# Two-layer trunk: state-space block, then top-64 sparse attention, with layer norms

A Trainium2 kernel in Tile, and a series of changes to it. Each change is traced through the code, then its result is given.

`Stream` walks a list of weight units: `nc.sync` loads each unit into a `raw` tile, the scalar engine and mostly the vector engine split it into `hi` and `lo` parts, and the unit's `pe` function issues its matmuls. After each unit, `run` advances every active generator by one `yield` step, starting in the unit for which `side` registered it; this fixes the order in which the scan, gate, index and head work is issued. The first layer's gated outputs go to `yg`, are projected, added to the residual and normalised into `x1T`; the second layer builds a top-64 mask `mb`, runs 32 heads into `OG`, and projects again. Large tiles share the tags `A`, `B` and `C` of the one-buffer pool `big`, and tracked reads and writes of each tile supply the waits between engines. At the last unit, `last` finishes the second layer norm in `fin` and stores eight 128 × 512 blocks to `out`.

## The inputs

The reference program's inputs, by name, type and shape:

~~~text
x: float32 [1, 256, 2048]
ssd_w_in: float32 [1, 2048, 10304]
ssd_conv_w: float32 [1, 4, 6144]
ssd_conv_b: float32 [1, 6144]
ssd_dt_bias: float32 [1, 64]
ssd_a_log: float32 [1, 64]
ssd_d_skip: float32 [1, 64]
ssd_norm_g: float32 [1, 4096]
ssd_w_out: float32 [1, 4096, 2048]
dsa_w_in: float32 [1, 2048, 4944]
dsa_q_norm_g: float32 [1, 512]
dsa_kv_norm_g: float32 [1, 256]
dsa_w_uq: float32 [1, 512, 4096]
dsa_w_uk: float32 [1, 32, 256, 128]
dsa_w_uv: float32 [1, 32, 256, 128]
dsa_w_idx_q: float32 [1, 512, 1024]
dsa_w_out: float32 [1, 4096, 2048]
ln_g: float32 [2, 2048]
ln_b: float32 [2, 2048]
~~~

## The kernel

This version passes the check below.

~~~python
import math
from contextlib import ExitStack
import concourse.bass as bass
import concourse.tile as tile
from concourse import mybir
from concourse.masks import make_identity
from concourse._compat import with_exitstack
F32 = mybir.dt.float32
F32R = mybir.dt.float32r
I32 = mybir.dt.int32
AF = mybir.ActivationFunctionType
ALU = mybir.AluOpType
PSUM = bass.MemoryType.PSUM
P = 128
T = 256
D = 2048
KT = D // P
NG = 8
NH1 = 64
NH2 = 32
NIX = 16
ALPHA = 4.0 ** 0.25
LN_EPS = 1e-5
RMS_EPS = 1e-6
ATT_SCALE = 128.0 ** -0.5
BIG = 1.5e38
GONE = -3.4e38
MAGIC = 1597463007.0
A2 = -(0.5 ** (1 / 3))
A1 = (-A2 / 2) ** (1 / 3)
A0 = -((A1 / 2) ** (1 / 3))
MAGIC1 = MAGIC + math.log2(-A0) * 2.0 ** 23 - 2.0 ** 31
PC_CONV = 0
PC_NORM = 240
PC_SKIP = 272
PC_LNG = 304
PC_LNB = 320
PC_QG = 336
PC_KVG = 340
PC_N = 342
RAW = 3
SPLIT = 4
DT_AT = 2
ON_ACT = 1
EARLY = 4
class Unit:
    def __init__(self, src, width, pe):
        self.src, self.width, self.pe = src, width, pe
class Stream:
    def __init__(self, nc, wraw, whi, wlo):
        self.nc, self.wraw, self.whi, self.wlo = nc, wraw, whi, wlo
        self.units, self.starts, self.active = [], {}, []
        self.raws, self.parts = {}, {}
        self.pos = self.ready = 0
        self.limit = 1 << 30
    def add(self, src, width, pe):
        self.units.append(Unit(src, width, pe))
        return len(self.units) - 1
    def side(self, i, gen):
        self.starts.setdefault(i, []).append(gen)
    def load(self, i):
        if i < len(self.units):
            u = self.units[i]
            r = self.wraw.tile([P, 1024], F32, tag="raw", name=f"raw{i}")
            self.nc.sync.dma_start(r[:, :u.width], u.src)
            self.raws[i] = r
    def convert(self, i, eng):
        if i < len(self.units):
            w = self.units[i].width
            r = self.raws.pop(i)
            h = self.whi.tile([P, 1024], F32R, tag="hi", name=f"hi{i}")
            l = self.wlo.tile([P, 1024], F32R, tag="lo", name=f"lo{i}")
            self.nc.scalar.activation(h[:, :w], r[:, :w], AF.Copy)
            eng.tensor_sub(l[:, :w], r[:, :w], h[:, :w].bitcast(F32))
            self.parts[i] = (h, l)
        self.load(i + RAW)
    def convert_to(self, end, eng=None):
        while self.ready < min(end, self.limit):
            self.convert(self.ready, eng or self.nc.vector)
            self.ready += 1
    def run(self, end):
        while self.pos < end:
            i = self.pos
            self.convert_to(i + SPLIT)
            self.units[i].pe(*self.parts.pop(i))
            self.active += [fn(*a) for fn, *a in self.starts.pop(i, [])]
            self.active = [g for g in self.active if next(g, self) is not self]
            self.pos += 1
    def drain(self):
        for g in self.active:
            for _ in g:
                pass
        self.active = []
@with_exitstack
def trunk_kernel(ctx: ExitStack, tc: tile.TileContext, x, xt, w1, wdt, dtp, prm, wo1,
                 wkv, wcq, wix, wg, wab, wo2, lnr, out):
    nc = tc.nc
    ctx.enter_context(tc.manual_schedule())
    cpool = ctx.enter_context(tc.tile_pool(name="cpool", bufs=1))
    big = ctx.enter_context(tc.tile_pool(name="big", bufs=1))
    wraw = ctx.enter_context(tc.tile_pool(name="wraw", bufs=RAW))
    whi = ctx.enter_context(tc.tile_pool(name="whi", bufs=SPLIT))
    wlo = ctx.enter_context(tc.tile_pool(name="wlo", bufs=SPLIT))
    dram = ctx.enter_context(tc.tile_pool(name="dram", bufs=1, space=bass.MemoryType.DRAM))
    p_acc = ctx.enter_context(tc.tile_pool(name="p_acc", bufs=3, space=PSUM))
    p_y = ctx.enter_context(tc.tile_pool(name="p_y", bufs=2, space=PSUM))
    p_m = ctx.enter_context(tc.tile_pool(name="p_m", bufs=2, space=PSUM))
    p_s = ctx.enter_context(tc.tile_pool(name="p_s", bufs=1, space=PSUM))
    st = Stream(nc, wraw, whi, wlo)
    v = nc.vector
    def acc_tile(name):
        return p_acc.tile([P, 512], F32, tag="acc", name=name)
    def y_tile(name):
        return p_y.tile([P, 512], F32, tag="y", name=name)
    def m_tile(name):
        return p_m.tile([P, 512], F32, tag="m", name=name)
    def s_tile(name):
        return p_s.tile([P, 512], F32, tag="s", name=name)
    xT = big.tile([P, KT, 2 * T], F32R, tag="A", name="xT")
    scr = big.tile([P, 8192], F32, tag="C", name="scr")
    xr = scr[:, 0:4096].rearrange("p (k t) -> p k t", k=KT)
    w_dt = scr[:, 4096:5120].rearrange("p (k c) -> p k c", k=KT)
    par = cpool.tile([P, PC_N], F32, tag="par", name="par")
    dtb = cpool.tile([NH1, 2], F32, tag="dtb", name="dtb")
    nc.gpsimd.dma_start(dtb, dtp)
    nc.gpsimd.dma_start(par, prm)
    ident = cpool.tile([P, P], F32, tag="ident", name="ident")
    make_identity(nc, ident)
    cmask = cpool.tile([P, 384], F32, tag="cmask", name="cmask")
    nc.gpsimd.memset(cmask, 1.0)
    for a, w in ((0, 256), (256, 128)):
        nc.gpsimd.affine_select(out=cmask[:, a:a + w], in_=cmask[:, a:a + w], pattern=[[1, w]],
                                compare_op=ALU.is_ge, fill=0.0, base=0, channel_multiplier=-1)
    sel = cpool.tile([P, 2, 64], F32, tag="sel", name="sel")
    nc.gpsimd.memset(sel, 0.0)
    for k in range(2):
        nc.gpsimd.memset(sel[:, k, k:k + 1], 1.0 / 512.0)
    convh = cpool.tile([P, 240], F32, tag="convh", name="convh")
    yg = [big.tile([P, KT, 2 * T], F32R, tag="B", name="yg0"), None]
    def rsqrt(pool, dst, val, n, w, tag):
        t = pool.tile([n, w], F32, tag=tag, name=tag)
        v.tensor_scalar(t.bitcast(I32), val.bitcast(I32), 1, None, op0=ALU.logical_shift_right)
        v.tensor_scalar(dst.bitcast(I32), t.bitcast(I32), -1, MAGIC, op0=ALU.mult, op1=ALU.add)
        for k in range(3):
            v.tensor_mul(t, dst, dst)
            v.scalar_tensor_tensor(t, t, -0.5, val, op0=ALU.mult, op1=ALU.mult)
            v.scalar_tensor_tensor(dst, t, 1.5, dst, op0=ALU.add, op1=ALU.mult)
    def rsqrt1(dst, val, t):
        v.tensor_scalar(t.bitcast(I32), val.bitcast(I32), 1, None, op0=ALU.logical_shift_right)
        v.tensor_scalar(dst.bitcast(I32), t.bitcast(I32), -1, MAGIC1, op0=ALU.mult, op1=ALU.add)
        for a in (A0, A1, A2):
            v.tensor_scalar(t, dst, dst, val, op0=ALU.mult, op1=ALU.mult)
            v.scalar_tensor_tensor(dst, t, -3.0 * a * a, dst, op0=ALU.add, op1=ALU.mult)
    def now(gen):
        for _ in gen:
            pass
    ssd = ExitStack()
    sp1 = ssd.enter_context(tc.tile_pool(name="sp1", bufs=1))
    sp2 = ssd.enter_context(tc.tile_pool(name="sp2", bufs=2))
    sp3 = ssd.enter_context(tc.tile_pool(name="sp3", bufs=3))
    acs_d = dram.tile([NH1, T], F32, tag="acs_d", name="acs_d")
    dtk = sp1.tile([P, 2, NH1], F32, tag="dtk", name="dtk")
    ask = sp1.tile([P, 2, NH1], F32, tag="ask", name="ask")
    p_dt = y_tile("p_dt")
    def small(k, n=T):
        return scr[0:NH1, 5120 + T * k:5120 + T * k + n]
    def dt_steps():
        x0, e, s, z, q, dtT, acs = (small(k) for k in range(7))
        an = small(7, 1)
        nc.scalar.activation(x0, p_dt[0:NH1, 0:T], AF.Identity, bias=dtb[:, 0:1])
        nc.scalar.activation(an, dtb[:, 1:2], AF.Exp)
        v.scalar_tensor_tensor(e, x0, -1.0, x0, op0=ALU.mult, op1=ALU.min)
        v.tensor_scalar_mul(an, an, -1.0)
        nc.scalar.activation(e, e, AF.Exp)
        v.tensor_scalar_add(s, e, 2.0)
        v.reciprocal(z, s)
        yield
        v.tensor_mul(s, e, z)
        v.tensor_mul(z, s, s)
        v.tensor_scalar_mul(q, z, 1.0 / 17.0)
        yield
        for c in (15, 13, 11, 9, 7, 5, 3):
            v.scalar_tensor_tensor(q, q, 1.0 / c, z, op0=ALU.add, op1=ALU.mult)
            if c in (11, 5):
                yield
        yield
        v.scalar_tensor_tensor(q, q, 1.0, s, op0=ALU.add, op1=ALU.mult)
        v.tensor_scalar_max(x0, x0, 0.0)
        v.scalar_tensor_tensor(dtT, q, 2.0, x0, op0=ALU.mult, op1=ALU.add)
        v.tensor_scalar_mul(x0, dtT, an)
        v.tensor_tensor_scan(acs, x0, x0, 0.0, ALU.add, ALU.bypass)
        nc.gpsimd.dma_start(acs_d, acs)
        yield
        yield
        pt = m_tile("p_dtt")
        for k, src in enumerate((dtT, acs)):
            for h in range(2):
                o = k * 128 + h * 64
                nc.tensor.transpose(pt[:, o:o + 64], src[:, h * P:(h + 1) * P],
                                    ident[0:NH1, 0:NH1])
        yield
        v.tensor_copy(dtk.rearrange("p a b -> p (a b)"), pt[:, 0:128])
        v.tensor_copy(ask.rearrange("p a b -> p (a b)"), pt[:, 128:256])
        yield
        yg[1] = big.tile([P, KT, 2 * T], F32R, tag="C", name="yg1")
        yield
    def mm3(ps, hk, lk, both, first, last):
        nc.tensor.matmul(ps, hk, both, start=first, stop=False, skip_group_check=True)
        nc.tensor.matmul(ps[:, 0:T], lk, both[:, 0:T], start=False, stop=last,
                         skip_group_check=True)
    def stream_w(half, cell, name):
        def pe(h, l):
            if half == 0:
                cell["ps"] = acc_tile(name)
            for k in range(8):
                kt, ks = half * 8 + k, slice(k * P, (k + 1) * P)
                mm3(cell["ps"], h[:, ks], l[:, ks], cell["x"][0][:, kt, :], kt == 0, kt == 15)
        return pe
    def halves(dst, ps):
        nc.scalar.activation(dst, ps[:, T:2 * T], AF.Copy)
        yield
        v.tensor_add(dst, ps[:, 0:T], dst)
        yield
    G = [dict() for _ in range(NG)]
    MS = {}
    def conv_steps(g, kind, ci, cc, cell):
        ps = cell["ps"]
        acc = sp3.tile([P, T], F32, tag="cacc", name=f"ca{cc}")
        rw = sp3.tile([P, T], F32, tag="craw", name=f"cr{cc}")
        def w(k):
            return convh[:, cc * 5 + k:cc * 5 + k + 1]
        yield from halves(rw, ps)
        nc.scalar.activation(acc, rw, AF.Identity, scale=w(3), bias=w(4))
        yield
        for k in (2, 1, 0):
            d = 3 - k
            v.scalar_tensor_tensor(acc[:, d:], rw[:, :T - d], w(k), acc[:, d:],
                                   op0=ALU.mult, op1=ALU.add)
        yield
        nc.scalar.activation(rw, acc, AF.Tanh)
        yield
        if kind == "x":
            dst = sp2.tile([P, T], F32, tag="xs", name=f"xs{g}_{ci}", bufs=13)
        else:
            dst = sp1.tile([P, T], F32, tag=kind, name=f"{kind}{g}")
        v.scalar_tensor_tensor(dst, rw, 1.0, acc, op0=ALU.add, op1=ALU.mult)
        G[g][(kind, ci)] = dst
        yield
    def z_steps(g, ci, cell):
        ps = cell["ps"]
        zs = sp2.tile([P, T], F32, tag="zs", name=f"zs{g}_{ci}", bufs=4)
        yield from halves(zs, ps)
        th = sp3.tile([P, T], F32, tag="craw", name=f"zt{g}_{ci}")
        nc.scalar.activation(th, zs, AF.Tanh, scale=0.5)
        yield
        v.scalar_tensor_tensor(zs, th, 1.0, zs, op0=ALU.add, op1=ALU.mult)
        G[g][("z", ci)] = zs
        yield
    def cb_steps(g):
        pm = m_tile(f"cb{g}")
        b, c = G[g][("B", 0)], G[g][("C", 0)]
        nc.tensor.matmul(pm[:, 0:256], b[:, 0:P], c, start=True, stop=True)
        nc.tensor.matmul(pm[:, 256:384], b[:, P:T], c[:, P:T], start=True, stop=True)
        yield
        cm = sp2.tile([P, 384], F32, tag="cbm", name=f"cbm{g}")
        v.tensor_mul(cm, pm[:, 0:384], cmask)
        G[g]["cbm"] = cm
        yield
    def abc_steps(g, c):
        h = g * 8 + 2 * c
        a = sp3.tile([P, 2, T], F32, tag="abc", name=f"abc{h}")
        nc.gpsimd.dma_start(a, acs_d[h:h + 2, :].rearrange("(o h) t -> o h t", o=1)
                            .broadcast_to([P, 2, T]))
        G[g][("abc", c)] = a
        yield
    def m_steps(g, c):
        a = G[g].pop(("abc", c))
        es = []
        for k in range(2):
            hh = g * 8 + 2 * c + k
            e = sp3.tile([P, 384], F32, tag="E", name=f"E{hh}")
            for s, o in ((0, 0), (1, 256)):
                src, dst = a[:, k, s * P:T], e[:, o:o + T - s * P]
                if k < ON_ACT:
                    nc.scalar.activation(dst, src, AF.Relu, scale=-1.0, bias=ask[:, s, hh:hh + 1])
                else:
                    v.tensor_scalar(dst, src, ask[:, s, hh:hh + 1], 0.0,
                                    op0=ALU.subtract, op1=ALU.min)
            es.append(e)
        yield
        for k, e in enumerate(es):
            nc.scalar.activation(e, e, AF.Exp, scale=-1.0 if k < ON_ACT else 1.0)
        yield
        ms = []
        for k, e in enumerate(es):
            hh = g * 8 + 2 * c + k
            m = sp2.tile([P, 384], F32, tag="M", name=f"M{hh}", bufs=4)
            v.tensor_mul(m, e, G[g]["cbm"])
            ms.append(m)
        G[g][("M", c)] = ms
        yield
    def xst_steps(g, half):
        xsT = sp3.tile([P, 2, 2, P], F32, tag="xsT", name=f"xsT{g}_{half}")
        pm = m_tile(f"pxs{g}_{half}")
        for c in (0, 1):
            for s in (0, 1):
                o = (2 * s + c) * P
                nc.tensor.transpose(pm[:, o:o + P],
                                    G[g][("x", 2 * half + c)][:, s * P:(s + 1) * P], ident)
        yield
        h0 = g * 8 + 4 * half
        v.tensor_mul(xsT.rearrange("p s c (k q) -> p s (c k) q", k=2),
                     pm.rearrange("p (s h q) -> p s h q", s=2, h=4),
                     dtk[:, :, h0:h0 + 4].unsqueeze(3).broadcast_to([P, 2, 4, 64]))
        G[g][("xsT", half)] = xsT
        yield
    def y_steps(g, c):
        ms = G[g].pop(("M", c))
        py = y_tile(f"y{g}_{c}")
        xsT = G[g][("xsT", c // 2)]
        for s in (0, 1):
            ws = slice(s * 256, 256 + s * 128)
            for k in (0, 1):
                ks = slice(64 * k, 64 * k + 64)
                nc.tensor.matmul(py[ks, s * P:T], xsT[:, s, c % 2, ks], ms[k][:, ws],
                                 start=(s == 0), stop=(s == 1), skip_group_check=True)
        yield
        vt = G[g][("x", c)]
        j = PC_SKIP + g * 4 + c
        v.scalar_tensor_tensor(vt, vt, par[:, j:j + 1], py[:, 0:T], op0=ALU.mult, op1=ALU.add)
        v.tensor_mul(vt, vt, G[g].pop(("z", c)))
        yield
        sq = sp1.tile([P, T], F32, tag="sq", name=f"sq{g}_{c}")
        nc.scalar.activation(sq, vt, AF.Square)
        yield
        yield
        b, k = divmod(g, 2)
        if k == 0 and c == 0:
            MS[b] = s_tile(f"ms{b}")
        nc.tensor.matmul(MS[b][0:64, 0:T], sel[:, k, :], sq,
                         start=(k == 0 and c == 0), stop=(k == 1 and c == 3))
        yield
    def norm_steps(b):
        ms = sp1.tile([2, T], F32, tag="ms", name=f"msv{b}")
        nc.scalar.activation(ms, MS[b][0:2, 0:T], AF.Copy)
        md, rd = (dram.tile([2, T], F32, tag=t, name=f"{t}{b}") for t in ("ms_d", "rs_d"))
        nc.gpsimd.dma_start(md, ms)
        col = sp1.tile([P, 4], F32, tag="col", name=f"col{b}")
        rcl = sp1.tile([P, 4], F32, tag="rcl", name=f"rcl{b}")
        nc.gpsimd.dma_start(col, md.rearrange("g (q j) -> (g q) j", j=4))
        yield
        yield
        yield
        v.tensor_scalar_add(col, col, 4.0 * RMS_EPS)
        rsqrt(sp1, rcl, col, P, 4, "rq")
        nc.gpsimd.dma_start(rd.rearrange("g (q j) -> (g q) j", j=4), rcl)
        rb = sp1.tile([P, 2, T], F32, tag="rb", name=f"rbs{b}")
        nc.gpsimd.dma_start(rb, rd.rearrange("(o g) t -> o g t", o=1).broadcast_to([P, 2, T]))
        yield
        yield
        yield
        fts = {}
        for c in range(10):
            if c > 1:
                cc = 8 * b + c - 2
                dst = yg[cc // 16][:, cc % 16, :]
                v.tensor_sub(dst[:, T:2 * T], fts.pop(c - 2), dst[:, 0:T].bitcast(F32))
            if 0 < c < 9:
                cc = 8 * b + c - 1
                nc.scalar.activation(yg[cc // 16][:, cc % 16, 0:T], fts[c - 1], AF.Copy)
            if c < 8:
                g, cc = 2 * b + c // 4, 8 * b + c
                ft = fts[c] = sp3.tile([P, T], F32, tag="yf", name=f"yf{cc}")
                v.scalar_tensor_tensor(ft, G[g].pop(("x", c % 4)),
                                       par[:, PC_NORM + cc:PC_NORM + cc + 1],
                                       rb[:, c // 4, :], op0=ALU.mult, op1=ALU.mult)
            yield
            if b < 3:
                yield
    xcell = [xT]
    for g in range(NG):
        for kind, n in (("B", 1), ("C", 1), ("x", 4), ("z", 4)):
            for ci in range(n):
                cell = {"x": xcell}
                for half in range(2):
                    k = len(st.units)
                    i = st.add(w1[k], 1024, stream_w(half, cell, f"acc{k}"))
                if kind == "z":
                    st.side(i, (z_steps, g, ci, cell))
                else:
                    cc = {"x": g * 4 + ci, "B": 32 + g, "C": 40 + g}[kind]
                    st.side(i, (conv_steps, g, kind, ci, cc, cell))
    n_ssd = len(st.units)
    def out_proj(arr, act, name, evac, lead, tail):
        cells = [{} for _ in range(4)]
        def mm(n, kb, h, l, half):
            ps = cells[n]["ps"][half]
            for k in range(2):
                kk = kb * 2 + k
                a = act[kk // 16][:, kk % 16, :]
                ah = a[:, half * P:(half + 1) * P]
                al = a[:, T + half * P:T + (half + 1) * P]
                hs, ls = h[:, k * 512:(k + 1) * 512], l[:, k * 512:(k + 1) * 512]
                nc.tensor.matmul(ps, ah, hs, start=(kk == 0), stop=False)
                nc.tensor.matmul(ps, ah, ls, start=False, stop=False)
                nc.tensor.matmul(ps, al, hs, start=False, stop=(kk == 31))
        held = []
        def unit(n, kb):
            def pe(h, l):
                if kb == 0:
                    mk = (acc_tile, y_tile)[n % 2]
                    cells[n]["ps"] = [mk(f"{name}{n}_{j}") for j in range(2)]
                mm(n, kb, h, l, 0)
                if n == 3 and kb >= 12:
                    held.append((n, kb, h, l))
                    if kb == 15:
                        tail(cells[n], held, mm)
                else:
                    mm(n, kb, h, l, 1)
            i = st.add(arr[n * 16 + kb], 1024, pe)
            if kb == 15 and n < 3:
                for half in range(2):
                    st.side(i, (evac, n, half, cells[n]))
        for n in (0, 1):
            for kb in range(lead):
                unit(n, kb)
        for n in (0, 1):
            for kb in range(lead, 16):
                unit(n, kb)
        for n in (2, 3):
            for kb in range(16):
                unit(n, kb)
    L = {}
    def residual(n, half, cell):
        cs = slice(n * 512, (n + 1) * 512)
        rr = L["r"][:, half, cs]
        v.scalar_tensor_tensor(rr, L["x"][:, half, cs], ALPHA, cell["ps"][half],
                               op0=ALU.mult, op1=ALU.add)
        v.bn_stats(L["st"][:, half, n, :], rr)
        yield
    out_proj(wo1, yg, "o1_", residual, 12, lambda *a: L["tail1"](*a))
    n_o1 = len(st.units)
    st.limit = n_o1
    st.side(DT_AT, (dt_steps,))
    for g in range(NG):
        u = 20 * g
        gap = 5 if g < 7 else 2
        st.side(u + 9, (cb_steps, g))
        st.side(u + 13, (xst_steps, g, 0))
        st.side(u + 18, (xst_steps, g, 1))
        for c in range(4):
            st.side(max(u + 5 + gap * c, 9 + c), (abc_steps, g, c))
            st.side(u + 13 + gap * c, (m_steps, g, c))
            st.side(u + 18 + max(gap * c, 2 * c), (y_steps, g, c))
        if g % 2:
            st.side(u + 18 + gap * 3 + 6, (norm_steps, g // 2))
    def load_x(a, b):
        nc.sync.dma_start(xr[:, a:b, :], xt[:, a:b, :])
    def split_x(a, b):
        nc.scalar.activation(xT[:, a:b, 0:T], xr[:, a:b, :], AF.Copy)
        v.tensor_sub(xT[:, a:b, T:2 * T], xr[:, a:b, :], xT[:, a:b, 0:T].bitcast(F32))
    load_x(0, 4)
    st.load(0)
    load_x(4, 8)
    load_x(8, 12)
    st.load(1)
    load_x(12, 16)
    st.load(2)
    nc.sync.dma_start(w_dt, wdt)
    split_x(0, 4)
    st.convert_to(1)
    split_x(4, 8)
    split_x(8, 12)
    st.convert_to(2)
    split_x(12, 16)
    st.run(DT_AT)
    for kt in range(KT):
        nc.tensor.matmul(p_dt[0:NH1, 0:T], w_dt[:, kt, :], xr[:, kt, :],
                         start=(kt == 0), stop=(kt == KT - 1))
    v.tensor_scalar_mul(convh, par[:, PC_CONV:PC_CONV + 240], 0.5)
    st.run(n_ssd + 27)
    ssd.close()
    d1 = ctx.enter_context(tc.tile_pool(name="d1", bufs=1))
    d2 = ctx.enter_context(tc.tile_pool(name="d2", bufs=2))
    rx = big.tile([P, 4, D], F32, tag="A", name="rx")
    L["r"], L["x"] = rx[:, 0:2, :], rx[:, 2:4, :]
    L["st"] = d1.tile([P, 2, 4, 6], F32, tag="st", name="st1")
    for n in range(2):
        cs = slice(n * 1024, (n + 1) * 1024)
        nc.gpsimd.dma_start(L["x"][:, :, cs], x[:, cs].rearrange("(h p) c -> p h c", p=P))
    x1_d = dram.tile([P, 2, D], F32, tag="x1_d", name="x1_d")
    def ln_stats(half):
        mv, rs, ve, t = (d1.tile([P, k], F32, tag=f"{t}{half}", name=f"{t}{half}")
                         for t, k in (("mv", 2), ("rs", 1), ("ve", 1), ("t", 1)))
        v.bn_aggr(mv, L["st"][:, half].rearrange("p a b -> p (a b)"))
        v.tensor_scalar_add(ve, mv[:, 1:2], LN_EPS)
        rsqrt1(rs, ve, t)
        return mv, rs
    X1 = []
    def stream_tok(kb, width, cell, name, held=None):
        def mm(kb, h, l, half):
            ps = cell["ps"][half][:, 0:width]
            for k in range(2):
                kt = kb * 2 + k
                ah = X1[0][:, kt, half * P:(half + 1) * P]
                al = X1[0][:, kt, T + half * P:T + (half + 1) * P]
                hs, ls = h[:, k * width:(k + 1) * width], l[:, k * width:(k + 1) * width]
                nc.tensor.matmul(ps, ah, hs, start=(kt == 0), stop=False)
                nc.tensor.matmul(ps, ah, ls, start=False, stop=False)
                nc.tensor.matmul(ps, al, hs, start=False, stop=(kt == 15))
        def pe(h, l):
            if kb == 0:
                cell["ps"] = [acc_tile(f"{name}{j}") for j in range(2)]
            mm(kb, h, l, 0)
            if held is None:
                mm(kb, h, l, 1)
                return
            held.append((kb, h, l))
            if len(held) == EARLY:
                L["second_half"](0)
                for a in held:
                    mm(*a, 1)
                L["second_half"](1)
        return pe
    GT = {}
    def gate_steps(h, cell):
        ps = cell["ps"]
        g = d2.tile([P, T], F32, tag="gate", name=f"gate{h}", bufs=12)
        yield from halves(g, ps)
        th = d2.tile([P, T], F32, tag="og", name=f"gth{h}", bufs=3)
        nc.scalar.activation(th, g, AF.Tanh, scale=0.5)
        yield
        v.scalar_tensor_tensor(g, th, 1.0, g, op0=ALU.add, op1=ALU.mult)
        GT[h] = g
        yield
    def add_gate(h):
        cell = {"x": xcell}
        for half in range(2):
            i = st.add(wg[h * 2 + half], 1024, stream_w(half, cell, f"g{h}"))
        st.side(i, (gate_steps, h, cell))
    A = {}
    def lat_norm(cell, width, g0, nt, name, dst):
        bs = d1.tile([P, 2, 6], F32, tag=name + "b", name=name + "b")
        mv = d1.tile([P, 2, 2], F32, tag=name + "m", name=name + "m")
        ss = d1.tile([P, 2], F32, tag=name + "s", name=name + "s")
        rs = d1.tile([P, 2], F32, tag=name + "r", name=name + "r")
        ps, tok, dst = cell["ps"], A[name], A[dst]
        for half in range(2):
            nc.scalar.activation(tok[:, half, :], ps[half][:, 0:tok.shape[2]], AF.Copy)
            v.bn_stats(bs[:, half], ps[half][:, 0:width])
        yield
        for half in range(2):
            v.bn_aggr(mv[:, half, :], bs[:, half])
        v.tensor_mul(ss, mv[:, :, 0], mv[:, :, 0])
        v.scalar_tensor_tensor(ss, ss, RMS_EPS, mv[:, :, 1], op0=ALU.add, op1=ALU.add)
        rsqrt(d1, rs, ss, P, 2, "sq")
        for half in range(2):
            v.tensor_scalar_mul(tok[:, half, 0:width], tok[:, half, 0:width], rs[:, half:half + 1])
        yield
        yield
        for q in range(nt // 2):
            pm = m_tile(f"{name}t{q}")
            for k in range(2):
                for half in range(2):
                    o = k * T + half * P
                    c = (2 * q + k) * P
                    nc.tensor.transpose(pm[:, o:o + P], tok[:, half, c:c + P], ident)
            yield
            for k in range(2):
                kt = 2 * q + k
                gs = par[:, g0 + kt:g0 + kt + 1]
                hi, lo = dst[:, kt, 0:T], dst[:, kt, T:2 * T]
                nc.scalar.activation(hi, pm[:, k * T:(k + 1) * T], AF.Copy, scale=gs)
                v.scalar_tensor_tensor(lo, pm[:, k * T:(k + 1) * T], gs, hi.bitcast(F32),
                                       op0=ALU.mult, op1=ALU.subtract)
            yield
    def kidx_steps(cell):
        yield
        tok, kd = A["kv"], A["kd"]
        v.tensor_scalar_mul(A["wi"], tok[:, :, 320:336], 0.25 * 0.125)
        for k in range(2):
            v.tensor_copy(kd[:, :, k * 64:(k + 1) * 64], tok[:, :, 256:320])
        yield
        yield
        pm = m_tile("kdt")
        for half in range(2):
            nc.tensor.transpose(pm[:, half * P:(half + 1) * P], kd[:, half, :], ident)
        yield
        for k in range(2):
            ks = slice(64 * k, 64 * k + 64)
            v.tensor_copy(A["kp"][ks, k, :], pm[ks, 0:T])
        yield
    cells = {"kv": {}, "q": {}}
    held = []
    for kb in range(8):
        i = st.add(wcq[kb], 1024, stream_tok(kb, 512, cells["q"], "qp",
                                             held if kb < EARLY else None))
    st.side(i, (lat_norm, cells["q"], 512, PC_QG, 4, "q", "cqT"))
    for kb in range(8):
        i = st.add(wkv[kb], 672, stream_tok(kb, 336, cells["kv"], "kvp"))
    st.side(i, (lat_norm, cells["kv"], 256, PC_KVG, 2, "kv", "ckvT"))
    st.side(i, (kidx_steps, cells["kv"]))
    gates = iter(range(NH2))
    for _ in range(3):
        add_gate(next(gates))
    def idx_pe(q, cell):
        def pe(h, l):
            cell["ps"] = acc_tile(f"ix{q}")
            for k in range(2):
                ps = cell["ps"][:, k * T:(k + 1) * T]
                for kt in range(4):
                    o = (k * 4 + kt) * P
                    nc.tensor.matmul(ps, h[:, o:o + P], cqT[:, kt, 0:T], start=(kt == 0), stop=False)
                    nc.tensor.matmul(ps, h[:, o:o + P], cqT[:, kt, T:2 * T], start=False, stop=False)
                    nc.tensor.matmul(ps, l[:, o:o + P], cqT[:, kt, 0:T], start=False, stop=(kt == 3))
        return pe
    def idx_steps(q, cell):
        qx = A["qx"][:, q]
        nc.scalar.activation(qx.rearrange("p a b -> p (a b)"), cell["ps"], AF.Copy)
        yield
        yield
        kp = A["kp"]
        wi = A["wi"]
        sc = A["sc"]
        for k in range(2):
            c = 2 * q + k
            pa = y_tile(f"sa{c}")
            pb = m_tile(f"sb{c}")
            nc.tensor.matmul(pa, qx[:, k, P:T], kp.rearrange("p a b -> p (a b)"),
                             start=True, stop=True)
            nc.tensor.matmul(pb[:, 0:T], qx[:, k, 0:P], kp[:, :, 0:P], start=True, stop=True)
            ra, rb = A["ra"][:, k], A["rb"][:, k]
            yield
            nc.scalar.activation(ra, pa, AF.Relu)
            nc.scalar.activation(rb, pb[:, 0:T], AF.Relu)
            for j in range(2):
                hd = 2 * c + j
                v.scalar_tensor_tensor(sc[:, 128:384], ra[:, j * T:(j + 1) * T],
                                       wi[:, 1, hd:hd + 1], sc[:, 128:384],
                                       op0=ALU.mult, op1=ALU.add)
                v.scalar_tensor_tensor(sc[:, 0:128], rb[:, j * P:(j + 1) * P],
                                       wi[:, 0, hd:hd + 1], sc[:, 0:128],
                                       op0=ALU.mult, op1=ALU.add)
        yield
    def top_steps():
        sc = A["sc"]
        for k in range(8):
            for j, (a, b) in enumerate(((0, 128), (128, 384))):
                m8 = d2.tile([P, 8], F32, tag=f"m8{j}", name=f"m8_{k}_{j}")
                v.max(m8, sc[:, a:b])
                v.match_replace(sc[:, a:b], m8, sc[:, a:b], GONE)
            yield
        v.tensor_scalar(mb, sc, -3.2e38, -BIG, op0=ALU.is_gt, op1=ALU.mult)
        v.tensor_add(mb, mb, A["cb"])
        yield
    for q in range(4):
        cell = {}
        i = st.add(wix[q], 1024, idx_pe(q, cell))
        st.side(i, (idx_steps, q, cell))
    st.side(i + 5, (top_steps,))
    for _ in range(5):
        add_gate(next(gates))
    PR = {}
    def pair_a(p):
        def pe(h, l):
            pk, pv = acc_tile(f"k{p}"), acc_tile(f"v{p}")
            for k in range(2):
                ps = pk[:, k * T:(k + 1) * T]
                for ct in range(2):
                    o = ct * 256 + k * P
                    nc.tensor.matmul(ps, h[:, o:o + P], ckvT[:, ct, 0:T], start=(ct == 0), stop=False)
                    nc.tensor.matmul(ps, h[:, o:o + P], ckvT[:, ct, T:2 * T], start=False, stop=False)
                    nc.tensor.matmul(ps, l[:, o:o + P], ckvT[:, ct, 0:T], start=False, stop=(ct == 1))
            for s in range(2):
                ps = pv[:, s * T:(s + 1) * T]
                for ct in range(2):
                    o = 512 + ct * 256
                    ch = ckvT[:, ct, s * P:(s + 1) * P]
                    cl = ckvT[:, ct, T + s * P:T + (s + 1) * P]
                    nc.tensor.matmul(ps, ch, h[:, o:o + T], start=(ct == 0), stop=False)
                    nc.tensor.matmul(ps, ch, l[:, o:o + T], start=False, stop=False)
                    nc.tensor.matmul(ps, cl, h[:, o:o + T], start=False, stop=(ct == 1))
            PR[p] = {"pk": pk, "pv": pv}
        return pe
    def pair_b(p):
        def pe(h, l):
            pq = acc_tile(f"q{p}")
            for k in range(2):
                ps = pq[:, k * T:(k + 1) * T]
                for kt in range(4):
                    o = (k * 4 + kt) * P
                    nc.tensor.matmul(ps, h[:, o:o + P], cqT[:, kt, 0:T], start=(kt == 0), stop=False)
                    nc.tensor.matmul(ps, h[:, o:o + P], cqT[:, kt, T:2 * T], start=False, stop=False)
                    nc.tensor.matmul(ps, l[:, o:o + P], cqT[:, kt, 0:T], start=False, stop=(kt == 3))
            PR[p]["pq"] = pq
        return pe
    def evac_steps(p, names):
        for nm in names:
            t = d2.tile([P, 2, T], F32, tag="h" + nm, name=f"h{nm}{p}", bufs=3)
            nc.scalar.activation(t.rearrange("p a b -> p (a b)"), PR[p]["p" + nm], AF.Copy)
            PR[p][nm] = t
        yield
    def head_steps(h):
        p, k = divmod(h, 2)
        qT, kT, vv = PR[p]["q"][:, k, :], PR[p]["k"][:, k, :], PR[p]["v"]
        pl = y_tile(f"lg{h}")
        nc.tensor.matmul(pl[:, 0:128], qT[:, 0:P], kT[:, 0:P], start=True, stop=True)
        nc.tensor.matmul(pl[:, 128:384], qT[:, P:T], kT, start=True, stop=True)
        yield
        lg = d2.tile([P, 384], F32, tag="lg", name=f"lgs{h}")
        mx = d2.tile([P, 2], F32, tag="mx", name=f"mx{h}")
        sm = d2.tile([P, 2], F32, tag="sm", name=f"sm{h}")
        rn = d2.tile([P, 2], F32, tag="rn", name=f"rn{h}")
        parts = ((0, 0, 128), (1, 128, 384))
        for j, a, b in parts:
            v.tensor_tensor_reduce(out=lg[:, a:b], in0=pl[:, a:b], in1=mb[:, a:b],
                                   scale=-ATT_SCALE, scalar=3.0e38, op0=ALU.add, op1=ALU.min,
                                   accum_out=mx[:, j:j + 1])
        yield
        for j, a, b in parts:
            nc.scalar.activation(lg[:, a:b], lg[:, a:b], AF.Exp, scale=-1.0,
                                 bias=mx[:, j:j + 1], accum_out=sm[:, j:j + 1])
        yield
        v.reciprocal(rn, sm)
        for j, a, b in parts:
            v.tensor_scalar(lg[:, a:b], lg[:, a:b], rn[:, j:j + 1], 0.5,
                            op0=ALU.mult, op1=ALU.mult)
        yield
        yield
        pt = m_tile(f"pt{h}")
        for a in (0, 128, 256):
            nc.tensor.transpose(pt[:, a:a + 128], lg[:, a:a + 128], ident)
        yield
        prT = d2.tile([P, 384], F32, tag="prT", name=f"prT{h}")
        nc.scalar.activation(prT, pt[:, 0:384], AF.Copy)
        yield
        yield
        po = y_tile(f"o{h}")
        nc.tensor.matmul(po[:, 0:T], vv[:, 0, k * P:(k + 1) * P], prT[:, 0:256],
                         start=True, stop=False)
        nc.tensor.matmul(po[:, P:T], vv[:, 1, k * P:(k + 1) * P], prT[:, 256:384],
                         start=False, stop=True)
        yield
        og = d2.tile([P, T], F32, tag="og", name=f"og{h}", bufs=3)
        v.tensor_mul(og, po[:, 0:T], GT.pop(h))
        if h == 0:
            OG.append(big.tile([P, KT, 2 * T], F32R, tag="A", name="og0"))
        if h == 16:
            OG.append(big.tile([P, KT, 2 * T], F32R, tag="C", name="og1"))
        dst = OG[h // 16][:, h % 16, :]
        yield
        nc.scalar.activation(dst[:, 0:T], og, AF.Copy)
        yield
        v.tensor_sub(dst[:, T:2 * T], og, dst[:, 0:T].bitcast(F32))
        yield
    OG = []
    left = NH2 - 8
    for p in range(NH2 // 2):
        src = wab[2 * p]
        i = st.add(wab[2 * p], 1024, pair_a(p))
        st.side(i, (evac_steps, p, ("k", "v")))
        i = st.add(wab[2 * p + 1], 1024, pair_b(p))
        st.side(i, (evac_steps, p, ("q",)))
        st.side(i + 2, (head_steps, 2 * p))
        st.side(i + 5, (head_steps, 2 * p + 1))
        n = (left * (p + 1)) // 16 - (left * p) // 16
        for _ in range(n):
            add_gate(next(gates))
    n_heads = len(st.units)
    def residual2(n, half, cell):
        cs = slice(n * 512, (n + 1) * 512)
        rr = L["r"][:, half, cs]
        v.scalar_tensor_tensor(rr, rr, ALPHA, cell["ps"][half], op0=ALU.mult, op1=ALU.add)
        v.bn_stats(L["st"][:, half, n, :], rr)
        yield
    out_proj(wo2, OG, "o2_", residual2, 13, lambda *a: L["tail2"](*a))
    pts = {}
    def normed(half):
        mv, rs = ln_stats(half)
        for n in range(4):
            s = L["r"][:, half, n * 512:(n + 1) * 512]
            v.tensor_scalar(s, s, mv[:, 0:1], rs, op0=ALU.subtract, op1=ALU.mult)
    def turn(half, q):
        pts[half, q] = pm = (m_tile, m_tile, s_tile, y_tile)[q](f"x1t{half}{q}")
        for j in range(4):
            kt = 4 * q + j
            nc.tensor.transpose(pm[:, j * P:(j + 1) * P], L["r"][:, half, kt * P:(kt + 1) * P],
                                ident)
    def put(half, q):
        t = d2.tile([P, 4, P], F32, tag="hv", name=f"x1f{half}{q}", bufs=3)
        for j in range(4):
            kt = 4 * q + j
            gs, bs = (par[:, c + kt:c + kt + 1] for c in (PC_LNG, PC_LNB))
            nc.scalar.activation(t[:, j, :], pts[half, q][:, j * P:(j + 1) * P], AF.Identity,
                                 scale=gs, bias=bs)
        hi, lo = (X1[0][:, 4 * q:4 * q + 4, o + half * P:o + (half + 1) * P] for o in (0, T))
        v.tensor_copy(hi, t)
        v.tensor_sub(lo, t, hi.bitcast(F32))
    def tail1(cell, held, mm):
        now(residual(3, 0, cell))
        normed(0)
        X1.append(big.tile([P, KT, 2 * T], F32R, tag="B", name="x1T"))
        xcell[0] = X1[0]
        for a in held[:3]:
            mm(*a, 1)
        turn(0, 0)
        turn(0, 1)
        mm(*held[3], 1)
        turn(0, 2)
        turn(0, 3)
        st.limit = n_o1 + EARLY
        st.convert_to(n_o1 + 1, nc.gpsimd)
        st.convert_to(n_o1 + 2)
        st.convert_to(n_o1 + 3, nc.gpsimd)
        put(0, 0)
        now(residual(3, 1, cell))
        put(0, 1)
        st.convert_to(n_o1 + EARLY, nc.gpsimd)
        normed(1)
        put(0, 2)
        put(0, 3)
    def second_half(k):
        if k == 0:
            for q in range(4):
                turn(1, q)
        for q in range(2 * k, 2 * k + 2):
            put(1, q)
        st.limit = 1 << 30
    L.update(tail1=tail1, second_half=second_half)
    st.run(n_o1)
    st.drain()
    sC = big.tile([P, 8192], F32, tag="C", name="sC")
    o = [0]
    def area(*shape):
        n = math.prod(shape)
        t = sC[:, o[0]:o[0] + n]
        o[0] += n
        if len(shape) == 2:
            t = t.rearrange("p (a b) -> p a b", a=shape[0])
        elif len(shape) == 3:
            t = t.rearrange("p (a b c) -> p a b c", a=shape[0], b=shape[1])
        return t
    A.update(kv=area(2, 336), q=area(2, 512), wi=area(2, NIX), kd=area(2, P),
             kp=area(2, T), qx=area(4, 2, T), ra=area(2, 512), rb=area(2, T), sc=area(384),
             cb=area(384))
    ckvT = d1.tile([P, 2, 2 * T], F32R, tag="ckvT", name="ckvT")
    cqT = d1.tile([P, 4, 2 * T], F32R, tag="cqT", name="cqT")
    A.update(ckvT=ckvT, cqT=cqT)
    mb = d1.tile([P, 384], F32, tag="mb", name="mb")
    nc.gpsimd.memset(A["kp"], 0.0)
    nc.gpsimd.memset(A["cb"], 0.0)
    for a, w, b in ((0, 128, 0), (128, 256, 128)):
        nc.gpsimd.affine_select(out=A["cb"][:, a:a + w], in_=A["cb"][:, a:a + w],
                                pattern=[[-1, w]], compare_op=ALU.is_ge, fill=-BIG, base=b,
                                channel_multiplier=1)
    nc.gpsimd.tensor_copy(A["sc"], A["cb"])
    st.run(n_o1 + EARLY)
    for n in range(4):
        cs = slice(n * 512, (n + 1) * 512)
        gb = [d2.tile([P, 512], F32, tag=t, name=f"gb{n}_{t}", bufs=3) for t in ("hk", "hq")]
        for k in range(2):
            nc.gpsimd.dma_start(gb[k], lnr[k:k + 1, cs].broadcast_to([P, 512]))
        for half in range(2):
            s = L["r"][:, half, cs]
            nc.gpsimd.tensor_mul(s, s, gb[0])
            nc.gpsimd.tensor_add(s, s, gb[1])
        nc.gpsimd.dma_start(x1_d[:, :, cs], L["r"][:, :, cs])
    def last(cell, held, mm):
        def stats(half):
            now(residual2(3, half, cell))
            mv, rs = ln_stats(half)
            nm = d1.tile([P, 1], F32, tag=f"nm{half}", name=f"nm{half}")
            v.scalar_tensor_tensor(nm, mv[:, 0:1], -1.0, rs, op0=ALU.mult, op1=ALU.mult)
            return mv, rs, nm
        def finish(half, n, on_v, mv, rs, nm):
            cs = slice(n * 512, (n + 1) * 512)
            s = L["r"][:, half, cs]
            if on_v:
                v.scalar_tensor_tensor(s, s, mv[:, 0:1], gbf[:, 0, cs],
                                       op0=ALU.subtract, op1=ALU.mult)
                v.scalar_tensor_tensor(s, s, rs, gbf[:, 1, cs], op0=ALU.mult, op1=ALU.add)
            else:
                nc.scalar.activation(s, s, AF.Identity, scale=rs, bias=nm)
                nc.gpsimd.tensor_mul(s, s, gbf[:, 0, cs])
                nc.gpsimd.tensor_add(s, s, gbf[:, 1, cs])
        def store(half, n):
            cs = slice(n * 512, (n + 1) * 512)
            nc.sync.dma_start(out[half * P:(half + 1) * P, cs], L["r"][:, half, cs])
        s0 = stats(0)
        finish(0, 2, True, *s0)
        finish(0, 0, False, *s0)
        finish(0, 1, False, *s0)
        for a in held:
            mm(*a, 1)
        s1 = stats(1)
        finish(1, 0, False, *s1)
        finish(0, 3, True, *s0)
        for n in (1, 2, 3):
            finish(1, n, True, *s1)
        for a in ((0, 2), (0, 0), (0, 1), (0, 3), (1, 1), (1, 0), (1, 2), (1, 3)):
            store(*a)
    L["tail2"] = last
    st.run(n_heads)
    fin = big.tile([P, 4, D], F32, tag="B", name="fin")
    L["r"], gbf = fin[:, 0:2, :], fin[:, 2:4, :]
    nc.gpsimd.dma_start(fin[:, 0:2, :], x1_d)
    nc.gpsimd.dma_start(gbf, lnr[2:4, :].rearrange("(o h) t -> o h t", o=1).broadcast_to([P, 2, D]))
    st.run(len(st.units))
    st.drain()
def _arrays(i):
    import numpy as np
    def blocks(w, cols):
        k, n = w.shape
        w = w.reshape(k // 256, 2, P, n // cols, cols).transpose(3, 0, 2, 1, 4)
        return w.reshape(-1, P, 2 * cols)
    def columns(w):
        n = w.shape[1]
        return w.reshape(2, 8, P, n // P, P).transpose(3, 0, 2, 1, 4).reshape(-1, P, 1024)
    def chan(a):
        a = a.reshape((-1, P) + a.shape[1:])
        return np.swapaxes(a, 0, 1).reshape(P, -1)
    x = i["x"].reshape(T, D)
    w_in = i["ssd_w_in"][0]
    z, xs, bc = w_in[:, :4096], w_in[:, 4096:8192], w_in[:, 8192:10240]
    order = []
    for g in range(NG):
        order += [bc[:, g * P:(g + 1) * P], bc[:, 1024 + g * P:1024 + (g + 1) * P],
                  xs[:, g * 512:(g + 1) * 512], z[:, g * 512:(g + 1) * 512]]
    conv = np.concatenate([i["ssd_conv_w"][0].T, i["ssd_conv_b"][0][:, None]], 1)
    prm = np.concatenate([
        chan(conv), chan(i["ssd_norm_g"][0]), chan(np.repeat(i["ssd_d_skip"][0], 64)),
        chan(i["ln_g"][0]), chan(i["ln_b"][0]), chan(i["dsa_q_norm_g"][0]),
        chan(i["dsa_kv_norm_g"][0])], 1)
    d_in = i["dsa_w_in"][0]
    def pairs(w, nk):
        return w.reshape(nk, P, 16, 256).transpose(2, 1, 0, 3)
    uk, uv = (i[n][0].transpose(1, 0, 2).reshape(256, 4096) for n in ("dsa_w_uk", "dsa_w_uv"))
    wa = np.concatenate([pairs(uk, 2).reshape(16, P, 512), pairs(uv, 2).reshape(16, P, 512)], 2)
    wb = i["dsa_w_uq"][0].reshape(4, P, 16, 2, P).transpose(2, 1, 3, 0, 4).reshape(16, P, 1024)
    wix = i["dsa_w_idx_q"][0].reshape(4, P, 4, 2, P).transpose(2, 1, 3, 0, 4).reshape(4, P, 1024)
    return {
        "x": x,
        "xt": x.T.reshape(KT, P, T).transpose(1, 0, 2),
        "w1": columns(np.concatenate(order, 1)),
        "wdt": w_in[:, 10240:].reshape(KT, P, NH1).transpose(1, 0, 2),
        "dtp": np.stack([i["ssd_dt_bias"][0], i["ssd_a_log"][0]], 1),
        "prm": prm,
        "wo1": blocks(i["ssd_w_out"][0], 512),
        "wkv": blocks(d_in[:, 512:848], 336),
        "wcq": blocks(d_in[:, :512], 512),
        "wix": wix,
        "wg": columns(d_in[:, 848:]),
        "wab": np.stack([wa, wb], 1).reshape(32, P, 1024),
        "wo2": blocks(i["dsa_w_out"][0], 512),
        "lnr": np.concatenate([i["ln_g"][0:1], i["ln_b"][0:1], i["ln_g"][1:2], i["ln_b"][1:2]], 0),
    }
def kernel(**inputs):
    import numpy as _np
    import concourse.bacc as _bacc
    import concourse.tile as _tile
    from concourse import mybir as _mybir
    from concourse.bass_utils import run_bass_kernel_spmd as _run
    nc = _bacc.Bacc("TRN2", target_bir_lowering=False, num_devices=1)
    arrays, args = {}, []
    for name, a in _arrays({k: _np.asarray(a) for k, a in inputs.items()}).items():
        a = _np.ascontiguousarray(a)
        arrays[f"in_{name}_dram"] = a
        args.append(nc.dram_tensor(f"in_{name}_dram", a.shape, _mybir.dt.from_np(a.dtype), kind="ExternalInput").ap())
    args.append(nc.dram_tensor("out_0_dram", (T, D), _mybir.dt.float32, kind="ExternalOutput").ap())
    with _tile.TileContext(nc) as tc:
        trunk_kernel(tc, *args)
    r = _run(nc, [arrays], core_ids=[0])
    return r.results[0]["out_0_dram"].reshape(1, T, D)
~~~

## The check

Each version is built for the chip and then run in the instruction-level simulator with its race detector on. The run must end, and the outputs must be finite and agree with the reference within bounds. A version can fail by a data race (a PSUM bank conflict among them), a semaphore race, a deadlock, NaN or inf, wrong values, a read of memory that it has not written, or a refusal by the build. The simulator fills memory that was never written with NaN and refuses most reads of bytes that still belong to an earlier tile. Tile gives a tile its slot at its first write; tiles of one tag take their slots in the order in which the code first writes them, while other ready work may be reordered; a deadlock over slots is found when the kernel is built.

## Change 1, to the kernel above

~~~diff
--- before.py
+++ after.py
@@ -122,6 +122,11 @@
     w_dt = scr[:, 4096:5120].rearrange("p (k c) -> p k c", k=KT)
     par = cpool.tile([P, PC_N], F32, tag="par", name="par")
     dtb = cpool.tile([NH1, 2], F32, tag="dtb", name="dtb")
+    nc.sync.dma_start(xr[:, 0:2, :], xt[:, 0:2, :])
+    nc.gpsimd.dma_start(w_dt, wdt)
+    nc.sync.dma_start(xr[:, 2:6, :], xt[:, 2:6, :])
+    nc.gpsimd.dma_start(xr[:, 6:11, :], xt[:, 6:11, :])
+    nc.sync.dma_start(xr[:, 11:16, :], xt[:, 11:16, :])
     nc.gpsimd.dma_start(dtb, dtp)
     nc.gpsimd.dma_start(par, prm)
     ident = cpool.tile([P, P], F32, tag="ident", name="ident")
@@ -441,7 +446,7 @@
     out_proj(wo1, yg, "o1_", residual, 12, lambda *a: L["tail1"](*a))
     n_o1 = len(st.units)
     st.limit = n_o1
-    st.side(DT_AT, (dt_steps,))
+    st.side(0, (dt_steps,))
     for g in range(NG):
         u = 20 * g
         gap = 5 if g < 7 else 2
@@ -454,26 +459,11 @@
             st.side(u + 18 + max(gap * c, 2 * c), (y_steps, g, c))
         if g % 2:
             st.side(u + 18 + gap * 3 + 6, (norm_steps, g // 2))
-    def load_x(a, b):
-        nc.sync.dma_start(xr[:, a:b, :], xt[:, a:b, :])
-    def split_x(a, b):
+    for i in range(RAW):
+        st.load(i)
+    for a, b in ((0, 2), (2, 6), (6, 11), (11, 16)):
         nc.scalar.activation(xT[:, a:b, 0:T], xr[:, a:b, :], AF.Copy)
         v.tensor_sub(xT[:, a:b, T:2 * T], xr[:, a:b, :], xT[:, a:b, 0:T].bitcast(F32))
-    load_x(0, 4)
-    st.load(0)
-    load_x(4, 8)
-    load_x(8, 12)
-    st.load(1)
-    load_x(12, 16)
-    st.load(2)
-    nc.sync.dma_start(w_dt, wdt)
-    split_x(0, 4)
-    st.convert_to(1)
-    split_x(4, 8)
-    split_x(8, 12)
-    st.convert_to(2)
-    split_x(12, 16)
-    st.run(DT_AT)
     for kt in range(KT):
         nc.tensor.matmul(p_dt[0:NH1, 0:T], w_dt[:, kt, :], xr[:, kt, :],
                          start=(kt == 0), stop=(kt == KT - 1))
@@ -649,7 +639,8 @@
                 m8 = d2.tile([P, 8], F32, tag=f"m8{j}", name=f"m8_{k}_{j}")
                 v.max(m8, sc[:, a:b])
                 v.match_replace(sc[:, a:b], m8, sc[:, a:b], GONE)
-            yield
+            if k % 2:
+                yield
         v.tensor_scalar(mb, sc, -3.2e38, -BIG, op0=ALU.is_gt, op1=ALU.mult)
         v.tensor_add(mb, mb, A["cb"])
         yield
@@ -658,7 +649,7 @@
         i = st.add(wix[q], 1024, idx_pe(q, cell))
         st.side(i, (idx_steps, q, cell))
     st.side(i + 5, (top_steps,))
-    for _ in range(5):
+    for _ in range(3):
         add_gate(next(gates))
     PR = {}
     def pair_a(p):
@@ -754,7 +745,7 @@
         v.tensor_sub(dst[:, T:2 * T], og, dst[:, 0:T].bitcast(F32))
         yield
     OG = []
-    left = NH2 - 8
+    left = NH2 - 6
     for p in range(NH2 // 2):
         src = wab[2 * p]
         i = st.add(wab[2 * p], 1024, pair_a(p))
@@ -883,22 +874,18 @@
                 nc.scalar.activation(s, s, AF.Identity, scale=rs, bias=nm)
                 nc.gpsimd.tensor_mul(s, s, gbf[:, 0, cs])
                 nc.gpsimd.tensor_add(s, s, gbf[:, 1, cs])
-        def store(half, n):
-            cs = slice(n * 512, (n + 1) * 512)
-            nc.sync.dma_start(out[half * P:(half + 1) * P, cs], L["r"][:, half, cs])
+            nc.sync.dma_start(out[half * P:(half + 1) * P, cs], s)
         s0 = stats(0)
-        finish(0, 2, True, *s0)
         finish(0, 0, False, *s0)
         finish(0, 1, False, *s0)
+        finish(0, 2, True, *s0)
         for a in held:
             mm(*a, 1)
         s1 = stats(1)
+        finish(0, 3, True, *s0)
         finish(1, 0, False, *s1)
-        finish(0, 3, True, *s0)
         for n in (1, 2, 3):
             finish(1, n, True, *s1)
-        for a in ((0, 2), (0, 0), (0, 1), (0, 3), (1, 1), (1, 0), (1, 2), (1, 3)):
-            store(*a)
     L["tail2"] = last
     st.run(n_heads)
     fin = big.tile([P, 4, D], F32, tag="B", name="fin")
~~~

The change loads `xr` and `w_dt` at the kernel's start over two queues, starts `dt_steps` at unit 0, halves the yields in `top_steps`, moves two gates into the head pairs, and stores from `finish`. Two things are to be checked: whether `mb` is written before the first `head_steps` reads it, and whether `dt_steps` follows the `p_dt` matmuls and frees `scr` before `yg1` takes its slot.

Call the last `wix` unit I. Three gates take I+1 to I+6, `pair_a(0)` is I+7 and `pair_b(0)` I+8, so `st.side(i + 2, (head_steps, 2 * p))` starts head 0 at I+10. `top_steps` starts at I+5 and does two rounds per step: the eight rounds fill I+5 to I+8, and `mb` is written at I+9. Head 0 issues its logit matmuls at I+10 and reads `mb` in `v.tensor_tensor_reduce` at I+11, two units after the write.

The four `xr` DMAs cover 0:2, 2:6, 6:11 and 11:16, and one fills `w_dt`. The `p_dt` matmuls stand before `st.run(n_ssd + 27)`, now the first `run`, so `dt_steps` at unit 0 reads `p_dt` after kt = 15 was issued. Its last reads of `scr` are the `acs_d` DMA at unit 5 and the transposes at unit 7. `yg[1]` is created at unit 9 and first written by `norm_steps(2)`, started at unit 139, so tag `C` changes hands after them. The eight `finish` calls each store their own block after its last write.

Verdict: it passes the check.

Result: the version passed the check.

## Change 2, on top of change 1

~~~diff
--- before.py
+++ after.py
@@ -40,7 +40,6 @@
 PC_N = 342
 RAW = 3
 SPLIT = 4
-DT_AT = 2
 ON_ACT = 1
 EARLY = 4
 class Unit:
@@ -122,11 +121,6 @@
     w_dt = scr[:, 4096:5120].rearrange("p (k c) -> p k c", k=KT)
     par = cpool.tile([P, PC_N], F32, tag="par", name="par")
     dtb = cpool.tile([NH1, 2], F32, tag="dtb", name="dtb")
-    nc.sync.dma_start(xr[:, 0:2, :], xt[:, 0:2, :])
-    nc.gpsimd.dma_start(w_dt, wdt)
-    nc.sync.dma_start(xr[:, 2:6, :], xt[:, 2:6, :])
-    nc.gpsimd.dma_start(xr[:, 6:11, :], xt[:, 6:11, :])
-    nc.sync.dma_start(xr[:, 11:16, :], xt[:, 11:16, :])
     nc.gpsimd.dma_start(dtb, dtp)
     nc.gpsimd.dma_start(par, prm)
     ident = cpool.tile([P, P], F32, tag="ident", name="ident")
~~~

The change deletes the constant `DT_AT` and the five DMAs at the top of `trunk_kernel` that load `xr` and `w_dt` from `xt` and `wdt`. Two things are to be checked: whether every part of `xr` and `w_dt` is written before the `xT` split and the `p_dt` matmuls read it, and whether no remaining line refers to `DT_AT`.

`xr` is columns 0:4096 of `scr` and `w_dt` is columns 4096:5120. In the version it starts from, the five DMAs at the top are the only writers of either view; `load_x` and the `nc.sync` load of `w_dt` are no longer there. With the five deleted, `for i in range(RAW):` loads only `raw` tiles. Next comes `nc.scalar.activation(xT[:, a:b, 0:T], xr[:, a:b, :], AF.Copy)` with (0, 2), which reads columns 0:512 of `scr`. No write to `scr` precedes it, so it has no producer to wait for. The `p_dt` matmuls, next in the code, read `xr` and `w_dt`, equally unwritten parts of the same tile. The only remaining writes to `scr` are the `small(k)` areas from column 5120 up, issued later in `dt_steps`.

No remaining line reads `DT_AT`: `dt_steps` is registered by `st.side(0, (dt_steps,))` and the first run is `st.run(n_ssd + 27)`. Removing the name breaks nothing, so the kernel is built, and the simulator refuses the read of `scr`. A chip would compute from whatever SBUF held.

Verdict: it reads memory that it has not written, or goes out of bounds.

Result: the version read memory that it had not written, or went out of bounds.

~~~text
RuntimeError: Attempt to read data for sbuf tensor scr_87 (id: 7) accessed memory that's uninitialized
~~~

## Change 3, on top of change 1

~~~diff
--- before.py
+++ after.py
@@ -40,7 +40,6 @@
 PC_N = 342
 RAW = 3
 SPLIT = 4
-DT_AT = 2
 ON_ACT = 1
 EARLY = 4
 class Unit:
@@ -639,8 +638,7 @@
                 m8 = d2.tile([P, 8], F32, tag=f"m8{j}", name=f"m8_{k}_{j}")
                 v.max(m8, sc[:, a:b])
                 v.match_replace(sc[:, a:b], m8, sc[:, a:b], GONE)
-            if k % 2:
-                yield
+            yield
         v.tensor_scalar(mb, sc, -3.2e38, -BIG, op0=ALU.is_gt, op1=ALU.mult)
         v.tensor_add(mb, mb, A["cb"])
         yield
~~~

The change deletes the constant `DT_AT` and makes `top_steps` yield after every one of its eight rounds instead of every second one. Two things are to be checked: whether the write of `mb` at the end of `top_steps` is issued before the first `head_steps` reads `mb`, given three gates between the index units and `pair_a(0)`, and whether no remaining line refers to `DT_AT`.

Call the last `wix` unit I; `st.side(i + 5, (top_steps,))` starts the selection at I+5, and `run` gives each generator one step per unit. With a `yield` after each round, round k is issued at I+5+k, so round 7 falls at I+12 and the two lines that write `mb` at I+13. Three gates take I+1 to I+6, `pair_a(0)` is I+7, `pair_b(0)` is I+8, and head 0 starts at I+10. Its first step issues the logit matmuls; its second, at I+11, runs `v.tensor_tensor_reduce` with `in1=mb[:, a:b]`. The read is issued two units before the first write, so no producer exists for it to wait on.

`mb` belongs to `d1`, a pool opened after `ssd.close()` released the first layer's pools, so the bytes read there still belong to an earlier tile, and the simulator refuses the read. On a chip head 0 would add stale bytes to its logits. `DT_AT` plays no part: the version it starts from registers `dt_steps` at unit 0, and no line reads the constant.

Verdict: it reads memory that it has not written, or goes out of bounds.

Result: the version read memory that it had not written, or went out of bounds.

~~~text
RuntimeError: Attempt to read data for sbuf tensor mb_6957 (id: 1199) accessed memory that's potentially conflicting with
  - xs5_1_3917 (line 247, id: 673)
~~~

## Change 4, to the kernel above

~~~diff
--- before.py
+++ after.py
@@ -883,9 +883,7 @@
                 nc.scalar.activation(s, s, AF.Identity, scale=rs, bias=nm)
                 nc.gpsimd.tensor_mul(s, s, gbf[:, 0, cs])
                 nc.gpsimd.tensor_add(s, s, gbf[:, 1, cs])
-        def store(half, n):
-            cs = slice(n * 512, (n + 1) * 512)
-            nc.sync.dma_start(out[half * P:(half + 1) * P, cs], L["r"][:, half, cs])
+            (nc.sync if on_v else nc.scalar).dma_start(out[half * P:(half + 1) * P, cs], s)
         s0 = stats(0)
         finish(0, 2, True, *s0)
         finish(0, 0, False, *s0)
@@ -897,8 +895,6 @@
         finish(0, 3, True, *s0)
         for n in (1, 2, 3):
             finish(1, n, True, *s1)
-        for a in ((0, 2), (0, 0), (0, 1), (0, 3), (1, 1), (1, 0), (1, 2), (1, 3)):
-            store(*a)
     L["tail2"] = last
     st.run(n_heads)
     fin = big.tile([P, 4, D], F32, tag="B", name="fin")
~~~

The change removes `store` and its closing loop and has `finish` store its own block, from `nc.sync` when `on_v` is true and from `nc.scalar` otherwise. Two things are to be checked: whether the `nc.scalar` DMA's wait on `nc.gpsimd.tensor_add` can always be met without later work on the scalar queue, and whether the `finish` calls cover all eight blocks of `out` with final values.

With `on_v` false, `finish` issues the scalar activation, then `nc.gpsimd.tensor_mul`, `nc.gpsimd.tensor_add` and the `nc.scalar` DMA. The Trainium skill's page "DMA: Bandwidth & Descriptors" says a DMA's semaphore wait is held on the issuing sequencer, so the scalar queue stops there until the addition is done. That addition needs the multiplication, which needs `gbf`, loaded before `st.run(len(st.units))`, and the activation, which stands ahead of the DMA. The activation needs `rs` and `nm` from the vector engine. For half 1 these need the held matmuls, whose `h` and `l` were converted before their units' `pe` ran. Every wait points to an earlier line, none to later scalar work, so no circle forms.

The false calls are (0, 0), (0, 1) and (1, 0): three scalar DMAs. The true calls are (0, 2), (0, 3), (1, 1), (1, 2) and (1, 3): five sync DMAs. Together they name all eight blocks of `out`. Each DMA reads `s` after that branch's last write, and no later line writes a stored block.

Verdict: it passes the check.

Result: the version passed the check.

## Change 5, to the kernel above

~~~diff
--- before.py
+++ after.py
@@ -122,6 +122,11 @@
     w_dt = scr[:, 4096:5120].rearrange("p (k c) -> p k c", k=KT)
     par = cpool.tile([P, PC_N], F32, tag="par", name="par")
     dtb = cpool.tile([NH1, 2], F32, tag="dtb", name="dtb")
+    nc.sync.dma_start(xr[:, 0:2, :], xt[:, 0:2, :])
+    nc.gpsimd.dma_start(w_dt, wdt)
+    nc.sync.dma_start(xr[:, 2:6, :], xt[:, 2:6, :])
+    nc.gpsimd.dma_start(xr[:, 6:11, :], xt[:, 6:11, :])
+    nc.sync.dma_start(xr[:, 11:16, :], xt[:, 11:16, :])
     nc.gpsimd.dma_start(dtb, dtp)
     nc.gpsimd.dma_start(par, prm)
     ident = cpool.tile([P, P], F32, tag="ident", name="ident")
~~~

The change adds five DMAs at the top of `trunk_kernel` that load `xr` and `w_dt` over the sync and gpsimd queues, while the later `load_x` calls and the `w_dt` load remain. Two things are to be checked: whether each later load of `xr` and `w_dt` is ordered after the earlier one to the same bytes, and whether `split_x` and the `p_dt` matmuls read only fully landed data.

The new DMAs write `xr` slices 0:2, 2:6, 6:11 and 11:16; the later ones write 0:4, 4:8, 8:12 and 12:16. So `load_x(0, 4)` overlaps the first two, `load_x(4, 8)` the second and third, `load_x(8, 12)` the third and fourth, and `load_x(12, 16)` the fourth. `w_dt` is written from `nc.gpsimd` and then from `nc.sync`. The Trainium skill's page "DMA: Bandwidth & Descriptors" says that one queue does not order two DMAs, and that completion semaphores do. All these writes go to one tracked tile, `scr`, so each overlapping later write receives a wait on the earlier one. The early DMAs have no producer of their own, so those waits are met.

`split_x(a, b)` reads exactly the slice that `load_x(a, b)` wrote, and that load waited for the early writes under it; the activation and the subtraction wait for the load. The `p_dt` matmuls read `w_dt` after its second write and `xr` after all four loads. Both sets copy the same regions of `xt` and `wdt`, so the bytes read are the intended ones.

Verdict: it passes the check.

Result: the version passed the check.

## Change 6, to the kernel above

~~~diff
--- before.py
+++ after.py
@@ -649,7 +649,8 @@
                 m8 = d2.tile([P, 8], F32, tag=f"m8{j}", name=f"m8_{k}_{j}")
                 v.max(m8, sc[:, a:b])
                 v.match_replace(sc[:, a:b], m8, sc[:, a:b], GONE)
-            yield
+            if k % 2:
+                yield
         v.tensor_scalar(mb, sc, -3.2e38, -BIG, op0=ALU.is_gt, op1=ALU.mult)
         v.tensor_add(mb, mb, A["cb"])
         yield
~~~

The change makes `top_steps` yield after every second of its eight `v.max` and `v.match_replace` rounds instead of after each one. Two things are to be checked: whether the last `idx_steps` has issued all its additions into `sc` before `top_steps` first reads it, and whether `mb` is written from the fully reduced `sc` before the first `head_steps` reads it.

Call the last `wix` unit I. Its `idx_steps` starts there and takes one step per unit: the copy into `qx` at I, an empty step at I+1, the matmuls for k = 0 at I+2, the additions for k = 0 with the matmuls for k = 1 at I+3, and the additions for k = 1 into `sc` at I+4. `st.side(i + 5, (top_steps,))` issues the first `v.max` at I+5, after every addition. All of these accesses to `sc` are vector instructions on one tile, tracked in that order.

Two rounds per step put rounds 0 and 1 at I+5, 2 and 3 at I+6, 4 and 5 at I+7, and 6 and 7 at I+8. All eight rounds of eight maxima are issued before `mb` is written at I+9. Each `m8` tag has two slots, and a third tile's wait is on an earlier `match_replace`. Five gates take I+1 to I+10, `pair_a(0)` is I+11, `pair_b(0)` is I+12, and head 0 starts at I+14. It reads `mb` in its second step, at I+15, six units after the write.

Verdict: it passes the check.

Result: the version passed the check.
